# A change to a kernel

A Trainium2 kernel in raw Bass. Each change is traced through the code before it is run; then its result is given, and at the end why.

## The inputs

From the reference program:

~~~python
D_MODEL = 1024
BATCH = 1
SEQ = 512
DEPTH = 2
DN_HEADS = 4
DN_DK = 128
DN_DV = 128
DN_CONV = 4
DN_CHUNK = 64
DN_WIDTH = DN_HEADS * DN_DV
POOL_WINDOWS = (2, 4, 8, 16)
POOL_GROUP = 128
POOL_WIDTH = POOL_GROUP * len(POOL_WINDOWS)
SA_HEADS = 4
SA_HEAD_DIM = 128
SA_WIDTH = SA_HEADS * SA_HEAD_DIM
IDX_HEADS = 4
IDX_DIM = 64
TOPK_MAX = 256
Q_BLOCK = 128
ROPE_THETA = 10000.0
NORM_EPS = 1e-6
N_BRANCH = 3
BRANCH_WIDTH = 512
SPLIT_SIZES = (DN_WIDTH, DN_WIDTH, DN_WIDTH, DN_WIDTH, DN_HEADS, DN_HEADS,
               POOL_WIDTH, POOL_WIDTH,
               SA_WIDTH, SA_WIDTH, SA_WIDTH, SA_WIDTH, IDX_HEADS * IDX_DIM, IDX_DIM, IDX_HEADS,
               N_BRANCH * D_MODEL)
IN_WIDTH = sum(SPLIT_SIZES)
DEPTH_2 = 1
N_HEADS = 8
N_KV = 2
HEAD_DIM = 64
HPG = N_HEADS // N_KV
NSA_WIDTH = N_HEADS * HEAD_DIM
KV_WIDTH = N_KV * HEAD_DIM
ROPE_DIM = HEAD_DIM // 4
ROPE_THETA_2 = 500000.0
CMP_BLOCK = 32
CMP_STRIDE = 16
SLC_BLOCK = 64
N_SLC = 16
WINDOW = 512
def setup_inputs(seed=0):
    out = dict(first_inputs(seed))
    for name, value in second_inputs(seed + 1).items():
        if name != "x":
            out[name + "_2"] = value
    return out
def setup_inputs(seed=0):
    import zlib
    import numpy as np
    out = dict(_drawn_inputs(seed))
    spreads = {}
    factors = {'gate_b': 8.0,
     'dn_onorm': 5.524,
     'q_norm': 8.0,
     'k_norm': 8.0,
     'norm1_w_2': 8.0,
     'q_norm_w_2': 8.0,
     'k_norm_w_2': 21.816,
     'phi_k_pos_2': 64.0,
     'phi_v_pos_2': 194.68,
     'conv_b_2': 11.097,
     'lru_ba_2': 64.0,
     'lru_bx_2': 47.536,
     'norm2_w_2': 19.763}
    for name, (base, spread) in spreads.items():
        noise = np.random.default_rng([zlib.crc32(name.encode()), seed]).standard_normal(out[name].shape)
        drawn = base * np.exp(spread * noise) if base else spread * noise
        out[name] = jnp.asarray(drawn.astype(out[name].dtype))
    for name, factor in factors.items():
        out[name] = (out[name] * factor).astype(out[name].dtype)
    return out
~~~

## The kernel

This version passes the check below. Parts that the changes do not touch are left out, as marked.

~~~python
import math
from contextlib import ExitStack
import numpy as np
import concourse.bass as bass
from concourse import mybir
F32 = mybir.dt.float32
F32R = mybir.dt.float32r
ACT = mybir.ActivationFunctionType
ALU = mybir.AluOpType
AXX = mybir.AxisListType.X
T = 512
D = 1024
NK = 8
NEG = -1.0e30
MARK = -3.0e38
# ... lines 16 to 22 stand in the diff
RATES = (0.81, 0.764, 0.509, 0.8, 0.906)
def rows_and_gates():
    out = [("gate", 4)]
    for c in range(8):
        out += [("row", c), ("gate", 5 + 2 * c), ("gate", 6 + 2 * c)]
    return out + [("gate", j) for j in range(21, 24)]
def plan():
    out = []
    for l in range(2):
        out += [("gq", l, j) for j in range(4)]
# ... lines 33 to 36 left out
        out += [gate[i] if kind == "gate" else ("p", l, 3080 + 128 * i) for kind, i in rows_and_gates()]
# ... lines 38 to 64 left out
def pack_units(I):
# ... lines 66 to 72 left out
    for n, key in enumerate(keys):
        kind = key[0]
# ... lines 75 to 89 left out
        elif kind in ("gq", "oq", "q2q", "o2q", "f1q"):
# ... lines 91 to 115 left out
        self.at, self.parts, self.n = {}, [], 0
# ... lines 117 to 119 left out
        self.at[name] = (self.n, self.n + a.shape[1])
# ... lines 121 to 172 left out
    at, n = {}, 0
# ... lines 174 to 181 left out
        at[name] = (n, n + k)
        n += k
    return at, n
def pack_columns(I):
    at, n = column_names()
# ... lines 187 to 207 left out
    swapped = np.concatenate([np.arange(8, 16), np.arange(8), np.arange(16, 64)])
# ... lines 209 to 219 left out
    def then_inc(self, sem, n=1):
        return self
NOTHING = Nothing()
SHARED = {
# ... lines 224 to 230 left out
    "act_rows": "sum_hi qk_hi q2_hi k2_hi pl_p qk_sq qk_r q2_sq q2_r k2_sq k2_r conv_0 conv2_0 conv_th zc_a pl_a ga_a gelu_a rec_a",
    "act_attend": "sel_r sp_e ns_e cm_e gs_a",
    "act_compress": "cg_a ck_sq ck_r",
# ... lines 234 to 240 stand in the diff
    "dve_sums": "acc acc2 f_sq",
}
SEM_OF = {step: name for name, steps in SHARED.items() for step in steps.split()}
class Counts:
    def __init__(self, nc, stack):
        self.nc, self.stack, self.counting = nc, stack, True
        self.sems, self.n, self.value, self.used = {}, {}, {}, set()
    def sem(self, step):
        name = SEM_OF.get(step, step)
        if name not in self.sems:
            assert self.counting, name
            self.sems[name] = self.stack.enter_context(self.nc.semaphore("s_" + name))
        return self.sems[name]
    def turn(self, name, *key):
        self.sem(name)
        if self.counting:
            self.n[name] = self.n.get(name, 0) + 1
            assert (name, key) not in self.value, (name, key)
            self.value[(name, key)] = self.n[name]
    def sig(self, name, *key, by=1):
        s = self.sem(name)
        if not name.startswith("free"):
            of = SEM_OF.get(name, name)
            self.n[of] = self.n.get(of, 0) + by
            if self.counting:
                assert (name, key) not in self.value, (name, key)
                self.value[(name, key)] = self.n[of]
        if self.counting:
            assert (name, key) not in self.used, (name, key)
            self.used.add((name, key))
        assert (name, key) in self.value, (name, key)
        return s, by
    def dma(self, name, *key):
        return self.sig(name, *key, by=16)
    def at(self, name, *key):
        return (None, 0) if self.counting else (self.sem(name), self.value[(name, key)])
# ... lines 277 to 284 left out
    def wait_ge(self, sem, value):
        if self.e is not None and self.passed.get(sem.name, 0) < value:
            self.passed[sem.name] = value
            self.e.wait_ge(sem, value)
    def dma(self, out, in_):
        return NOTHING if self.e is None else self.e.dma_start(out, in_)
class Vec(Lane):
    def tt(self, out, a, b, op):
        return NOTHING if self.e is None else self.e.tensor_tensor(out, a, b, op)
# ... lines 294 to 300 left out
        return NOTHING if self.e is None else self.e.scalar_tensor_tensor(out=out, in0=a, scalar=s, in1=b, op0=op0, op1=op1)
# ... lines 302 to 339 left out
    def mm(self, out, lhsT, rhs, start, stop, share=False):
        return NOTHING if self.e is None else self.e.matmul(out, lhsT, rhs, start=start, stop=stop, skip_group_check=share)
# ... lines 342 to 347 left out
    for _ in main:
# ... lines 349 to 379 left out
def idle(n):
    for _ in range(n):
        yield
# ... lines 383 to 389 left out
def build(nc, units, consts, tabA, tabB, cols, poolw, lruw, phi1, phi2, x_in, x_out, cpack, apack, bpack):
# ... lines 391 to 394 left out
    names, _ = column_names()
    ctx = ExitStack()
    bk = Counts(nc, ctx)
    sig, dma, at, nth = bk.sig, bk.dma, bk.at, bk.nth
# ... lines 399 to 402 left out
    banks = [ctx.enter_context(nc.psum_tensor(f"bank{i}", [128, 512], F32)) for i in range(8)]
# ... lines 404 to 406 left out
    col = sb("col", [128, cols.shape[1]])
    colx = sb("colx", [128, 96])
    hh, hl = sb("hh", [128, 8, T], F32R), sb("hl", [128, 8, T], F32R)
# ... lines 410 to 412 left out
    tmp = [sb(f"tmp{i}", [128, T]) for i in range(4)]
    NS, AHEAD = 3, 3
    stage = [sb(f"st{i}", [128, U]) for i in range(NS)]
    wh = [sb(f"wh{i}", [128, U], F32R) for i in range(NS)]
    wl = [sb(f"wl{i}", [128, U], F32R) for i in range(NS)]
# ... lines 418 to 426 left out
    qk_d = nc.dram_tensor("qk", [128, 8, T], F32).ap()
# ... lines 428 to 432 left out
    xts = {"in": sb("xt_in", [128, 8, T], stack=xstack)}
    layer = []
    for l in range(2):
        L = Tiles()
# ... lines 437 to 439 left out
        L.yA = sb(f"yA{l}", [128, 4, T], stack=lay)
        L.bias3 = sb(f"bias{l}", [128, 256 + 384 + 512], stack=lay)
        L.wi = sb(f"wi{l}", [128, 4, 4], stack=lay)
        L.qi, L.ki = sb(f"qi{l}", [128, 2, T], stack=dn), sb(f"ki{l}", [128, T], stack=dn)
        L.rw = sb(f"rw{l}", [128, T], stack=dn)
        L.tpc = sb(f"tpc{l}", [128, 2, 4, 4], stack=dn)
        L.gcol = sb(f"gcol{l}", [128, 2, 4, 4], stack=dn)
        L.egl = sb(f"egl{l}", [128, 4, 4], stack=dn)
        L.qf, L.kf, L.vf = [sb(f"{n}f{l}", [128, 4, T], stack=dn) for n in "qkv"]
        L.hb2 = sb(f"hb{l}", [128, 24], stack=dn)
        L.aT = sb(f"aT{l}", [128, 4, 4, 128], stack=dtmp)
        L.lT = sb(f"lT{l}", [128, 4, 4, 128], stack=dtmp)
        L.kd = L.lT
        L.ik, L.iks = [L.lT[:, c, :, :].rearrange("p a b -> p (a b)") for c in range(2)]
        L.X0 = sb(f"X0{l}", [128, 4, 4, 128], stack=dtmp)
        L.vn, L.Sx = L.X0[:, 0, :, :], [L.X0[:, 1 + i, :, :] for i in range(2)]
        L.XT0 = sb(f"XT0{l}", [128, 4, 4, 128], stack=dtmp)
        L.Y = [sb(f"Y{e}{l}", [128, T], stack=dtmp) for e in range(2)]
        L.ER = sb(f"ER{l}", [128, 4, T], stack=dtmp)
        L.E, L.R = [L.ER[:, e, :] for e in range(2)], [L.ER[:, 2 + e, :] for e in range(2)]
        kv = sb(f"kv{l}", [128, 4, T], stack=dtmp)
        L.kb, L.vb = [kv[:, e, :] for e in range(2)], [kv[:, 2 + e, :] for e in range(2)]
        L.M, L.inv = kv[:, 0:2, :].rearrange("p a (j i) -> p (a j) i", i=32), kv[:, 2:4, :]
        L.X, L.XT = L.inv[:, 0, :].rearrange("p (i c) -> p i c", c=16), L.inv[:, 1, :].rearrange("p (c i) -> p c i", i=32)
        L.aa4 = L.E + L.R
        L.aa4k = [L.aT[:, c, :, :].rearrange("p a b -> p (a b)") for c in range(4)]
        L.m8s = sb(f"m8s{l}", [128, 8], stack=dtmp)
        L.scs = sb(f"scs{l}", [128, T], stack=dtmp)
        L.cdiag = sb(f"cdiag{l}", [128, 128], stack=dtmp)
        L.sqh, L.sql = [sb(f"{n}{l}", [128, T], F32R, stack=dtmp) for n in ("sqh", "sql")]
# ... lines 470 to 473 left out
        L.rwr = sb(f"rwr{l}", [128, T], F32R, stack=dr)
        sb(f"dr_small{l}", [128, 80], stack=dr)
        sb(f"dr_q{l}", [128, 4, T], stack=dr)
        L.kfr, L.vfr = [sb(f"{n}fr{l}", [128, 4, T], F32R, stack=dr) for n in "kv"]
        dr.close()
        lr = ExitStack()
        L.Lxr = [sb(f"Lxr{l}{i}", [128, T], F32R, stack=lr) for i in range(3)]
        lr.close()
        L.Lx = [sb(f"Lx{l}{i}", [128, T], stack=p3) for i in range(3)]
        L.qs, L.ks = [sb(f"{n}{l}", [128, 4, T], stack=p3) for n in ("qs", "ks")]
        sb(f"gapa{l}", [128, 80], stack=p3)
        L.acc = sb(f"acc{l}", [128, 8, T], stack=p3)
        L.cdg = sb(f"cdg{l}", [128, 128], stack=p3)
        L.pw = sb(f"pw{l}", [128, 4, 128], stack=p3)
        L.m8 = sb(f"m8{l}", [128, 16], stack=p3)
        L.st2 = sb(f"stat{l}", [128, 8], stack=p3)
        L.gt = [sb(f"gt{l}0", [128, T], stack=p3)]
        sb(f"gapy{l}", [128, 104], stack=p3)
        L.yh, L.yl = [sb(f"{n}{l}", [128, 4, T], F32R, stack=p3) for n in ("yh", "yl")]
        L.vs, L.zc = [sb(f"{n}{l}", [128, 4, T], stack=p3) for n in ("vs", "zc")]
        L.Px = sb(f"Px{l}", [128, 5 * 384], stack=p3)
# ... lines 495 to 497 left out
        L.mh, L.ml = [sb(f"{n}{l}", [128, 8, T], F32R, stack=p4) for n in ("mh", "ml")]
# ... lines 499 to 501 left out
        xts[l] = sb(f"xt{l}", [128, 8, T], stack=xstack)
    xstack.close()
    b2, comp, m3 = ExitStack(), ExitStack(), ExitStack()
    q2 = sb("q2", [128, 4, T], stack=b2)
    k2 = sb("k2", [128, 2, T], stack=b2)
# ... lines 507 to 514 left out
    oh, ol = [sb(n, [128, 8, T], F32R, stack=ov) for n in ("oh", "ol")]
# ... lines 516 to 562 left out
    def K(name, i=0, rows=slice(0, 128)):
        return col[rows, names[name][0] + i:names[name][0] + i + 1]
# ... lines 565 to 570 left out
    sq4 = lambda i: slice(128 * i, 128 * i + 128)
    R0, R1, R2, R3 = slice(0, 4), slice(32, 36), slice(64, 68), slice(96, 100)
    Q4 = [slice(32 * q, 32 * q + 32) for q in range(4)]
    order = [8 * n + m for n in (1, 0, 2) for m in range(8)]
    bias_at = (0, 0, 256, 640)
    norm_of = {"in": "norm0", 0: "norm1", "A": "nrmA", "B": "nrmB"}
    feeds = {"in": "n0", 0: "n1", "A": "nA", "B": "nB"}
    blocks4 = [(h, b) for h in range(4) for b in range(4)]
    heads2 = [(b, j, c, 2 if b < 2 else 1) for b in range(4) for j in range(2) for c in range(0, 4, 2 if b < 2 else 1)]
    ends2 = {n: (b, j) for n, (b, j, c, w) in enumerate(heads2) if c + w == 4}
    sC5 = sC.rearrange("p (g b c n) -> p g b c n", g=2, b=4, c=4)
# ... lines 582 to 588 stand in the diff
        return done(*key, k // 2) if k % 2 else at("pass", *key, k)
    def norm_sum(w):
        return banks[5] if w == "in" else nacc
    def row_tiles(c):
        return tmp[c % 2], pad[c % 2][:, 16:16 + T], (nacc, nr)[c % 2]
    def conv_tiles(c):
        return tmp[2 - 2 * (c % 2)], tmp[3 - 2 * (c % 2)]
# ... lines 596 to 599 left out
    tile_of = {what: i for i, what in enumerate(rows_and_gates())}
    def gate_bank(j):
        return tile_of["gate", j] % 2 if j >= 4 else j
    def row_bank(c):
        return tile_of["row", c] % 2
    def gate_key(l, j):
        return "p", l, 5452 + 1024 * (1, 0, 2)[j // 8] + 128 * (j % 8)
    def low(g, k):
        return at("hl_pool", g, k) if g[0] == "n" and k % 4 == 3 else at("hl", g, k)
    def merged(l, n, m):
        return at(f"free{m % 4}", "br", l, n, m) if n == 1 else at("acc", l, n, m)
    def tensor_program(e):
        pe = Ten(e)
        used, held = [0], [()] * 8
        def take(*key):
            n = used[0]
            assert keys[n] == key, (keys[n], key)
            used[0] += 1
            pe.wait_ge(*at("lo", n))
            return n
# ... lines 620 to 632 left out
        def tile(key, b, free, g):
            n = take(*key)
            o = bank(b, *free)
            for k in range(8):
                pe.wait_ge(*low(g, k))
                t = prod3(o, n, sq4(k), hh[:, k, :], hl[:, k, :], k == 0, k == 7)
                if k == 3:
                    yield
            t.then_inc(*sig("unit", n))
        def quad(key, frees, ready, xh, xl, after_k=None, then=None):
            start = 0
            if key == ("gq", 0):
                n, start = used[0], 1
                used[0] += 1
# ... lines 647 to 649 left out
                pe.wait_ge(*at("xh", "in", 0))
                for b in range(4):
                    pe.mm(banks[b][:], wh[n % NS][:, sq4(b)], xh[:, 0, :], True, False)
                pe.wait_ge(*ready(0))
                for b in range(4):
                    pe.mm(banks[b][:], wh[n % NS][:, sq4(b)], xl[:, 0, :], False, False)
                pe.wait_ge(*at("lo_first"))
# ... lines 657 to 666 stand in the diff
                        bank(b, *frees[b])
                    w = slice(512 * (k % 2) + 128 * b, 512 * (k % 2) + 128 * b + 128)
                    t = prod3(banks[b][:], n, w, xh[:, k, :], xl[:, k, :], k == 0, k == 7)
                    if k == 7 and b < 3:
                        t.then_inc(*sig("quad", *key, b))
                t.then_inc(*(sig("unit", n) if k % 2 else sig("pass", *key, k)))
                if k == after_k:
                    then()
        def norm(w, frees):
            def total():
# ... lines 677 to 680 left out
                else:
                    pe.wait_ge(*at("sum_lo", w))
                    summed(bank(7, "norm", w), onesr[:], tmpr[0][:], tmpr[1][:]).then_inc(*sig("norm_mm", w))
            quad(quads[w], frees, lambda k: at("xl", w, k), *raw[w], turn_of[w], total)
# ... lines 685 to 694 left out
        def proj(l):
            g = f"n{l}"
            def row(c):
                yield
                yield
                pe.wait_ge(*at("qk_lo", l, c))
                summed(bank(3, "qk_mean", l, c), meanr[:], layer[l].sqh[:], layer[l].sql[:]).then_inc(*sig("qk_mean", l, c))
# ... lines 702 to 1044 left out
        def nsa():
# ... lines 1046 to 1064 left out
            def turned(n):
                b, j, c, w = u[n]
                for g in range(2):
                    o = bank(5 + g, "ns_p", n, g)
                    pe.wait_ge(*at("ns_n", n, g))
                    for i in range(b + 1):
                        for k in range(w):
                            x = 128 * (b + 1) * k + 128 * i
                            t = pe.tr(o[:, sq4(w * i + k)], Ln2r[2 * (n % 2) + g][:, x:x + 128], identr[:])
                    t.then_inc(*sig("ns_t", n, g))
# ... lines 1075 to 1109 left out
        def merge3():
            for mp in range(4):
                n = take("nup", mp)
                for j in range(2):
# ... lines 1114 to 1118 left out
                    t.then_inc(*(sig("nup", m) if j == 0 else sig("unit", n)))
        def ffn():
            for half in range(2):
# ... lines 1122 to 1124 left out
                for m in range(8):
                    o = bank(m % 4, "f2", half, m)
                    for jj in range(2):
# ... lines 1128 to 1131 left out
                        t.then_inc(*sig("unit", n))
# ... lines 1133 to 1145 left out
        for _ in proj2():
# ... lines 1147 to 1153 left out
    def scalar_program(e):
        ac = Act(e)
        used, split = [0], [0]
        def ahead(n):
            while split[0] < min(n, n_units):
                u = split[0]
                split[0] += 1
                ac.wait_ge(*at(f"st{u % NS}", u))
                if u >= NS:
                    ac.wait_ge(*at("unit", u - NS))
                ac.cp(wh[u % NS][:], stage[u % NS][:]).then_inc(*sig("hi", u))
        def take(*key):
            n = used[0]
            assert keys[n] == key, (keys[n], key)
            used[0] += 1
            ahead(n + AHEAD)
        def tile(key):
            take(*key)
            yield
# ... lines 1173 to 1176 left out
        def raw_high(w, k):
            ac.act(raw[w][0][:, k, :], xts[w][:, k, :], ACT.Identity, K(norm_of[w], k), 0.0).then_inc(*sig("xh", w, k))
        def square(w, k):
            x = xts[w][:, k, :]
            if k == 0:
                ac.act(norm_sum(w)[:], x, ACT.Square, D ** -0.5).then_inc(*sig("sq", w, 0))
            else:
                if k > 4:
                    ac.wait_ge(*at("nacc", w, k - 4))
                ac.act(tmp[k % 4][:], x, ACT.Square, D ** -0.5).then_inc(*sig("sq", w, k))
        def norm(w):
            key, g = quads[w], feeds[w]
            rooted, split_k = False, 0
            if w != "in":
                ac.wait_ge(*at("nacc", w, 7))
                ac.cp(tmpr[0][:], nacc[:]).then_inc(*sig("sum_hi", w))
            for j in range(5):
                if j < 4:
# ... lines 1195 to 1201 stand in the diff
                    ac.act(banks[7][:], nr[:], ACT.Exp, -0.5).then_inc(*sig("nrb", w))
                    ac.act(nr[:], nr[:], ACT.Exp, -0.5).then_inc(*sig("nr", w))
                    rooted = True
                while rooted and split_k < 2 * j:
# ... lines 1206 to 1208 left out
                    ac.cp(hh[:, k, :], tmp[k % 4][:]).then_inc(*sig("hh", g, k))
                    split_k += 1
            ahead(used[0] + AHEAD)
        def halve(g, out, acc, m):
            ac.act(out[:, m, :], acc[:, m, :], ACT.Copy, 0.5).then_inc(*sig("hh", g, m))
        def gate(l, j):
            n, m, g, b = (1, 0, 2)[j // 8], j % 8, gate_at(j), gate_bank(j)
            bias = layer[l].hb2[:, 8 * n + m:8 * n + m + 1]
            if j < 4:
                ac.wait_ge(*at(f"free{j}", "gate", l, j))
                ac.act(tmp[g][:], tmp[g][:], ACT.Tanh, 0.5, bias).then_inc(*sig("gate0", l, j))
            else:
                ac.act(tmp[g][:], banks[b][:], ACT.Tanh, 0.5, bias).then_inc(*sig(f"free{b}", "gate", l, j))
        def front1(l):
            L = layer[l]
# ... lines 1224 to 1227 left out
            for c in range(12):
# ... lines 1229 to 1234 left out
                else:
                    ac.wait_ge(*at("conv_v", l, c - 2, 4))
# ... lines 1237 to 1245 left out
                if c >= 4:
                    f, h = c // 4 - 1, c % 4
                    ac.wait_ge(*at("conv_v", l, c - 4, 4))
                    ac.act((L.aa4, L.aa4k)[f][h][:], (L.qf, L.kf)[f][:, h, :], ACT.Square, 0.5).then_inc(*sig("dn_sq", l, f, h))
        def proj(l):
            def index_q(c):
                x = row_tiles(c)[0]
                if c == 0:
                    ac.wait_ge(*at("conv_v", l, 11, 4))
# ... lines 1255 to 1257 left out
            def row(c):
                b, (x, _, x2) = row_bank(c), row_tiles(c)
                ac.wait_ge(*done("p", l, 3080 + 128 * c))
                if c < 2:
                    ac.wait_ge(*at("qi", l, c))
                else:
                    ac.wait_ge(*at(f"spill{c % 2}", "qk", l, c - 2))
                ac.cp(x[:], banks[b][:]).then_inc(*sig(f"free{b}", "qk", l, c))
                ac.wait_ge(*at(f"free{b}", "qk", l, c))
                ac.act(x2[:], x[:], ACT.Square).then_inc(*sig("qk_sq", l, c))
                if c > 0:
                    ac.wait_ge(*at("qk_mean", l, c - 1))
                ac.act(layer[l].sqh[:], x[:], ACT.Square).then_inc(*sig("qk_hi", l, c))
                yield
                yield
                ac.wait_ge(*at("qk_mean", l, c))
                rnorm(x2[:], banks[3][:], 3, ("qk_mean", l, c), "qk_r", l, c)
                yield
            def gate_of(j):
                ac.wait_ge(*done(*gate_key(l, j)))
                ac.wait_ge(*(at("conv_v", l, 11, 4) if j < 6 else at(f"spill{gate_at(j)}", "gate", l, j - 2)))
# ... lines 1279 to 1627 left out
        def nsa():
# ... lines 1629 to 1633 left out
            for n in range(len(u) + 3):
# ... lines 1635 to 1642 left out
                if 2 <= n <= len(u) + 1:
                    b, j, c, w = u[n - 2]
                    if n == 2:
                        ac.wait_ge(*at("ol", 7))
# ... lines 1647 to 1674 left out
        def squares_high(half, j):
            ac.wait_ge(*at("f_sq", half, j))
            ac.wait_ge(*(done("f2", 1, 7) if half == 1 else done("f1q", 3)))
            ac.cp(fh[:, j, :], tmp[j % 4][:]).then_inc(*sig("fh", half, j))
        def ffn():
            for half in range(2):
                for j in range(16):
                    r = tmp[j % 4]
# ... lines 1683 to 1695 left out
                        ac.dma(x_out[:, m, :], xt2[:, m, :]).then_inc(*dma("out", m))
            ac.wait_ge(*nth("out", 16 * 8))
        ac.tables()
# ... lines 1699 to 1718 stand in the diff
            weave(proj(l), (delta(l), RATES[0]), (select(l), RATES[1]))
            weave(front3(l), (sparse(l), RATES[2]))
            ac.wait_ge(*done("br", l, 0, 3))
            ac.wait_ge(*at("free7", "C", l, 3))
            pair(l, 2, 3, layer[l].zc[:, 3, :])
            for _ in merge(l, 2):
                pass
            out(("o", l), l)
        lam = col[:, names["lam"][0]:names["lam"][1]]
# ... lines 1728 to 1732 left out
        norm("A")
        for _ in proj2():
# ... lines 1735 to 1738 left out
        out(("o2",), "B")
        norm("B")
        ffn()
    def vector_program(e):
        dv = Vec(e)
        def low_half(out, src, high, feed, k):
            dv.wait_ge(*at("hh", feed, k))
            dv.tt(out, src, high.bitcast(F32), ALU.subtract).then_inc(*sig("hl", feed, k))
        def square(w, k):
            if k > 0:
# ... lines 1749 to 1752 left out
                dv.tt(nacc[:] if k == 7 else a[:], a[:], tmp[k % 4][:], ALU.add).then_inc(*sig("nacc", w, k))
        def raw_low(w, k):
            dv.wait_ge(*at("xh", w, k))
            dv.stt(raw[w][1][:, k, :], xts[w][:, k, :], K(norm_of[w], k), raw[w][0][:, k, :].bitcast(F32), ALU.mult, ALU.subtract).then_inc(*sig("xl", w, k))
        def norm(w):
            x, g = xts[w], feeds[w]
            if w != "in":
                dv.wait_ge(*at("sum_hi", w))
                dv.tt(tmpr[1][:], nacc[:], tmpr[0][:].bitcast(F32), ALU.subtract).then_inc(*sig("sum_lo", w))
            dv.wait_ge(*at("nrb", w))
            for k in range(9):
                if k < 8:
                    if k >= 4:
                        dv.wait_ge(*at("hh", g, k - 4))
                        dv.wait_ge(*low(g, k - 4))
                    dv.stt(tmp[k % 4][:], x[:, k, :], K(norm_of[w], k), banks[7][:], ALU.mult, ALU.mult).then_inc(*sig("hb", w, k))
# ... lines 1769 to 1771 left out
        def halve(g, low, high, acc, m):
            dv.wait_ge(*at("hh", g, m))
            dv.stt(low[:, m, :], acc[:, m, :], 0.5, high[:, m, :].bitcast(F32), ALU.mult, ALU.subtract).then_inc(*sig("hl", g, m))
        def rope(out, src, rotated, s1, cos, sin, free, name, *key):
            dv.tt(s1, rotated, sin, ALU.mult).then_inc(*sig(*free))
            dv.tt(out, src, cos, ALU.mult).then_inc(*sig("rope", name, *key))
            dv.wait_ge(*at(*free))
            dv.wait_ge(*at("rope", name, *key))
            dv.tt(out, out, s1, ALU.add).then_inc(*sig(name, *key))
        def index(out, x, xs, swapped, name, *key):
            dv.wait_ge(*swapped)
            dv.tt(out, x[:], TA("cosI"), ALU.mult).then_inc(*sig("rope", name, *key, 0))
            dv.tt(xs, xs, TA("sinI"), ALU.mult).then_inc(*sig("rope", name, *key, 1))
            dv.wait_ge(*at("rope", name, *key, 1))
            dv.tt(out, out, xs, ALU.add).then_inc(*sig(name, *key))
        def front1(l):
            L = layer[l]
            a, b = names[f"gateb{l}"]
            dv.ts(L.hb2[:], col[:, a:b], 0.5, ALU.mult).then_inc(*sig("hb2", l))
            for j in range(4):
                dv.wait_ge(*low(f"n{l}", 7 - j))
                dv.wait_ge(*quad_done(j, "gq", l))
                dv.tt(tmp[3 - j][:], banks[j][:], nr[:], ALU.mult).then_inc(*sig(f"free{j}", "gate", l, j))
            dv.set(L.rw[:], 0.0).then_inc(*sig("rw0", l))
            def small(c):
# ... lines 1797 to 1803 left out
                if c == 5:
                    dv.wait_ge(*at("tab", "A"))
                    index(L.ki[:], L.ik, L.iks, at("swapik", l, 4), "ki", l)
            for c in range(12):
# ... lines 1808 to 1810 left out
                for i in range(1, 4):
                    if i > 1:
                        dv.wait_ge(*at("conv_v", l, c, i - 1))
                    t = dv.stt(cv[:, i:T], banks[b][:, 0:T - i], K(f"conv{l}", 4 * c + 3 - i), cv[:, i:T], ALU.mult, ALU.add)
                    t.then_inc(*(sig("conv_v", l, c, i) if i < 3 else sig(f"free{b}", "conv", l, c)))
                small(c)
                dv.wait_ge(*at("conv_th", l, c))
                dv.stt((L.qf, L.kf, L.vf)[c // 4][:, c % 4, :], th[:], 1.0, cv[:], ALU.add, ALU.mult).then_inc(*sig("conv_v", l, c, 4))
        def proj(l):
            L = layer[l]
# ... lines 1821 to 1823 left out
            dv.wait_ge(*at("tab", "A"))
            def index_q(c):
                x, xs, _ = row_tiles(c)
                yield
                yield
                index(L.qi[:, c, :], x, xs, at(f"swap{c}", "iq", l, 96), "qi", l, c)
            def row(c):
# ... lines 1831 to 1839 stand in the diff
                yield
                dv.wait_ge(*at("qk_n", l, c, 1))
                dv.tt(x[:], x[:], xs, ALU.add).then_inc(*sig("qk_n", l, c, 2))
                dv.wait_ge(*at("qk_n", l, c, 2))
                dv.wait_ge(*at("qk_r", l, c))
                dv.tt(x[:], x[:], x2[:], ALU.mult).then_inc(*sig("qk_o", l, c))
            def jobs():
                for c in range(2):
                    yield idle(1), index_q(c)
                for kind, i in rows_and_gates():
                    yield idle(1), row(i) if kind == "row" else idle(1)
            yield from lagged(jobs())
        def delta(l):
            L, aa4 = layer[l], layer[l].aa4
# ... lines 1854 to 1883 left out
            dv.tt(L.gcol[:, 1, :, :], f4(banks[5][:, 0:16]), gc, ALU.subtract).then_inc(*sig("free5", "gl", l))
# ... lines 1885 to 2076 left out
        def split(l, n, c, src):
            L = layer[l]
            dv.wait_ge(*at("yh", l, n, c))
            dv.tt(L.yl[:, c, :], src, L.yh[:, c, :].bitcast(F32), ALU.subtract).then_inc(*sig("yl", l, n, c))
# ... lines 2081 to 2124 left out
        def out(key, l):
            w = "A" if l == 1 else l
            for m in range(8):
                x = xts[w][:, m, :]
                dv.wait_ge(*(quad_done(m, key[0] + "q", *key[1:]) if m < 4 else done(*key, m)))
                dv.wait_ge(*at("x_in", l))
# ... lines 2131 to 2137 left out
            dv.stt(x, x, wcol, a, ALU.mult, ALU.mult).then_inc(*sig(name, *key))
        def proj2():
            dv.wait_ge(*at("tab", "B"))
# ... lines 2141 to 2150 stand in the diff
                yield
                dv.wait_ge(*at(*name, 1))
                dv.tt(out, out, x, ALU.add).then_inc(*sig(*name, 2))
                dv.wait_ge(*at(*name, 2))
                dv.wait_ge(*root)
                dv.tt(out, out, a, ALU.mult).then_inc(*sig(*last))
# ... lines 2157 to 2167 stand in the diff
            yield from lagged(jobs())
            for j in range(3):
                if j < 2:
# ... lines 2171 to 2176 left out
        def windows(j):
            a, b = names[("posk", "posv")[j]]
            pos = col[:, a:b]
# ... lines 2180 to 2207 left out
        def lru():
            def recurrence(c):
                xc, g2, b = xcs[c % 2], tmp[(2 * c + 1) % 4], gelu_bank(c)
                dv.wait_ge(*at("gelu_a", c, 2))
                if c > 0:
                    dv.wait_ge(*at("rec_v", c - 1, 5))
                dv.stt(gy[:], g2[:], 1.0, banks[b][:], ALU.add, ALU.mult).then_inc(*sig(f"free{b}", "g1", c))
                dv.wait_ge(*at("free3", "ii", c))
                dv.stt(ii[:], ii[:], 1.0, xc[:], ALU.add, ALU.mult).then_inc(*sig("rec_v", c, 0))
                yield
                dv.wait_ge(*at("rec_a", c, 2))
                dv.stt(rr[:], xc[:], 1.0, rr[:], ALU.add, ALU.mult).then_inc(*sig("rec_v", c, 1))
                dv.wait_ge(*at("rec_v", c, 1))
                dv.ts(rr[:], rr[:], 1e-18, ALU.max).then_inc(*sig("rec_v", c, 2))
                yield
                dv.wait_ge(*at("rec_a", c, 4))
                dv.stt(ii[:], ii[:], 0.5, rr[:], ALU.mult, ALU.mult).then_inc(*sig("rec_v", c, 3))
                dv.wait_ge(*at("rec_v", c, 3))
                dv.scan(xc[:], aa[:], ii[:], 0.0).then_inc(*sig("rec_v", c, 4))
                dv.wait_ge(*at("rec_v", c, 4))
                dv.stt(xc[:], xc[:], 0.5, gy[:], ALU.mult, ALU.mult).then_inc(*sig("rec_v", c, 5))
                yield
            prev = iter(())
            for c in range(8):
# ... lines 2232 to 2235 left out
                for i in range(1, 4):
                    if i > 1:
                        dv.wait_ge(*at("conv2", c, i - 1))
                    t = dv.stt(xc[:, i:T], banks[0][:, 0:T - i], K("conv2", 4 * c + 3 - i), xc[:, i:T], ALU.mult, ALU.add)
                    t.then_inc(*(sig("conv2", c, i) if i < 3 else sig("free0", "xc", c)))
# ... lines 2241 to 2244 left out
                dv.stt(g2[:], g2[:], 1.0 / 0.044715, banks[b][:], ALU.add, ALU.mult).then_inc(*sig("gelu", c, 2))
# ... lines 2246 to 2262 left out
        def nsa():
# ... lines 2264 to 2316 left out
            for c in range(4):
                dv.wait_ge(*at("yh2", c))
                dv.tt(yl2[:, c, :], onT[:, c, :], yh2[:, c, :].bitcast(F32), ALU.subtract).then_inc(*sig("yl2", c))
# ... lines 2320 to 2332 left out
        def squares_low(half, j):
            dv.wait_ge(*at("fh", half, j))
            dv.tt(fl[:, j, :], tmp[j % 4][:], fh[:, j, :].bitcast(F32), ALU.subtract).then_inc(*sig("fl", half, j))
        def ffn():
            for half in range(2):
                for j in range(16):
                    r = tmp[j % 4]
                    if half == 0 and j < 4:
                        dv.wait_ge(*low("nB", 4 + j))
# ... lines 2342 to 2357 left out
        dv.ts(onesr[:], zero[:, 0:128], 1.0, ALU.add)
        dv.ts(meanr[:], zero[:, 0:128], 1.0 / 128.0, ALU.add)
        for g, r in enumerate(G2):
# ... lines 2361 to 2373 stand in the diff
            L = layer[l]
            norm(("in", 0)[l])
            front1(l)
            weave(proj(l), (delta(l), RATES[0]), (select(l), RATES[1]))
            weave(front3(l), (sparse(l), RATES[2]))
            split(l, 2, 3, layer[l].zc[:, 3, :])
            for _ in merge(l, 2):
                pass
            out(("o", l), l)
        lam = col[:, names["lam"][0]:names["lam"][1]]
        ba, bx = [col[:, names[n][0]:names[n][1]] for n in ("ba", "bx")]
# ... lines 2385 to 2397 left out
        dv.wait_ge(*at("hb", "A", 7))
        for a in (q2, k2):
# ... lines 2400 to 2402 left out
        for _ in proj2():
# ... lines 2404 to 2407 left out
        out(("o2",), "B")
        norm("B")
        ffn()
    def pool_program(e):
        gp = Vec(e)
        used, split = [0], [0]
        def ahead(n):
            while split[0] < min(n, n_units):
                u = split[0]
                split[0] += 1
# ... lines 2418 to 2423 stand in the diff
                used[0] += 1
                ahead(used[0] - 1 + AHEAD)
        def tile():
            take()
# ... lines 2428 to 2441 stand in the diff
            for a in (L.X0, L.XT0):
                gp.wait_ge(*at("quad", "gq", l, 0))
                gp.set(a[:], 0.0).then_inc(*sig("x_zero", l, a is L.XT0))
            yield from idle(8)
            for n in range(5):
                if n > 0:
                    h = n - 1
                    gp.wait_ge(*at("h_eg", l, h))
                    gp.wait_ge(*at("h_kk", l, h))
                    gp.tt(L.qf[:, h, :], L.qf[:, h, :], L.Y[h % 2][:], ALU.mult).then_inc(*sig("h_qg", l, h))
                yield
        def lru():
            def parts(c):
                xc = xcs[c % 2]
                gp.wait_ge(*at("rec_v", c, 5))
                gp.cp(oh[:, c, :], xc[:]).then_inc(*sig("oh", c))
                gp.wait_ge(*at("oh", c))
                gp.tt(ol[:, c, :], xc[:], oh[:, c, :].bitcast(F32), ALU.subtract).then_inc(*sig("ol", c))
            for c in range(8):
# ... lines 2461 to 2463 left out
                if c == 1:
                    gp.wait_ge(*at("kz0"))
                    gp.set(vcz[:], 0.0).then_inc(*sig("vcz0"))
                    gp.set(sC, 0.0).then_inc(*sig("sC0"))
# ... lines 2468 to 2472 left out
        gp.wait_ge(*at("hi_first"))
        gp.tt(wl[0][:, 0:half], stage[0][:, 0:half], wh[0][:, 0:half].bitcast(F32), ALU.subtract).then_inc(*sig("lo_first"))
        gp.wait_ge(*at("hi", 0))
        gp.tt(wl[0][:, half:U], stage[0][:, half:U], wh[0][:, half:U].bitcast(F32), ALU.subtract).then_inc(*sig("lo", 0))
        split[0] = 1
# ... lines 2478 to 2490 stand in the diff
        take(60)
    def sync_program(e):
        sp = Lane(e)
        used, loaded = [0], [0]
        def feed(n):
            while loaded[0] < min(n, n_units):
                u = loaded[0]
                loaded[0] += 1
                if u >= NS:
                    sp.wait_ge(*at("lo", u - NS))
                sp.dma(stage[u % NS][:], units[u]).then_inc(*dma(f"st{u % NS}", u))
        def take(count=1):
            for _ in range(count):
                used[0] += 1
                feed(used[0] - 1 + AHEAD + NS)
        def tile():
            take()
            yield
        def proj(l):
            def swap(out, x, n, name, *key):
# ... lines 2511 to 2513 left out
            def index_q(c):
                x, xs, _ = row_tiles(c)
# ... lines 2516 to 2518 left out
            def row(c):
                x, xs, _ = row_tiles(c)
                sp.wait_ge(*at(f"free{row_bank(c)}", "qk", l, c))
                swap(xs, x, 64, f"swap{c % 2}", "qk", l, c)
                yield from idle(7)
                sp.wait_ge(*at("qk_o", l, c))
                sp.dma(qk_d[:, c, :], row_tiles(c)[0][:]).then_inc(*dma(f"spill{c % 2}", "qk", l, c))
            def gate(j):
                sp.wait_ge(*at(f"free{gate_bank(j)}", "gate", l, j))
                sp.dma(gates_d[order[j]], tmp[gate_at(j)][:]).then_inc(*dma(f"spill{gate_at(j)}", "gate", l, j))
# ... lines 2529 to 2533 left out
                    yield tile(), row(i) if kind == "row" else gate(i)
# ... lines 2535 to 2565 left out
        def gates(l, i):
            if i < 24:
# ... lines 2568 to 2570 left out
                sp.dma(layer[l].gt[i % 3][:], gates_d[order[i]]).then_inc(*dma(f"gt{i % 3}", l, i))
# ... lines 2572 to 2578 left out
        def proj2():
            for c in range(4):
                sp.wait_ge(*at(f"free{c}", "q2", c))
# ... lines 2582 to 2588 left out
            def key(j):
                sp.wait_ge(*at(f"free{6 + j}", "k2", j))
# ... lines 2591 to 2616 left out
        def lru():
# ... lines 2618 to 2624 left out
                    sp.wait_ge(*at("lru_mm", c))
                    sp.dma(lw[c % 2][:], lruw[:, :, c + 2, :]).then_inc(*dma(f"lw{c % 2}", c + 2))
                yield
            take()
# ... lines 2629 to 2642 stand in the diff
            take(4)
            take()
            for j in range(4):
                sp.wait_ge(*at("gate0", l, j))
                sp.dma(gates_d[order[j]], tmp[3 - j][:]).then_inc(*dma(f"spill{3 - j}", "gate", l, j))
            sp.dma(L.cdiag[:], cd_d[:, 384:512]).then_inc(*dma("cdiag", l))
            take(2)
            if l == 0:
                sp.dma(tabs[:, 0:apack.n], tabA).then_inc(*dma("tab", "A"))
# ... lines 2652 to 2661 left out
            for g in range(2):
                sp.wait_ge(*at(f"spill{g}", "qk", l, 6 + g))
# ... lines 2664 to 2671 left out
            for n in range(3):
                for mp in range(4):
# ... lines 2674 to 2676 left out
                    if (n, mp) == (2, 0):
# ... lines 2678 to 2680 left out
                        sp.dma(xts[l][:], (x_in, scratch)[l]).then_inc(*dma("x_in", l))
            take(8)
            sp.wait_ge(*at("free7", "x", l, 7))
            sp.dma(scratch, xts[l][:]).then_inc(*dma("kept_x", l))
        sp.dma(tabs[:, 0:bpack.n], tabB).then_inc(*dma("tab", "B"))
        take(4)
        sp.wait_ge(*at("kz0"))
        for _ in proj2():
# ... lines 2689 to 2693 left out
        sp.dma(xt2[:], scratch).then_inc(*dma("x_in", "B"))
# ... lines 2695 to 2701 left out
    with nc.Block() as block:
        @block.sync
        def _(e):
            sync_program(e)
        @block.tensor
        def _(e):
            tensor_program(e)
        @block.vector
        def _(e):
            vector_program(e)
        @block.scalar
        def _(e):
            scalar_program(e)
        @block.gpsimd
        def _(e):
# ... lines 2717 to 2742 left out
~~~

## The check

Each version is built for the chip and then run in the instruction-level simulator with its race detector on. The run must end, and the outputs must be finite and agree with the reference within bounds. A version can fail by a data race, a semaphore race, a deadlock, NaN or inf, wrong values, a read of memory that it has not written, or a refusal by the build. The simulator fills memory that was never written with NaN and refuses most reads of bytes that still belong to an earlier tile.

## Change 1, to the kernel above

~~~diff
--- before.py
+++ after.py
@@ -16,7 +16,7 @@
 EPS = 1e-6
 U = 1024
 INVERSE, BACK = 21, 11
-WARM = 4
+WARM = 3
 CUTS = (4, 8, 11, 14, 17, 21, 25)
 SELECT = (8, 12, 3)
 KEPT = (0, 1, 2, 3, 6, 7)
@@ -234,7 +234,7 @@
     "pool_zero": "vcz0 sC0",
     "dve_small": "exact colx identr rw0 hb2 small_v hn gcol lam kz0 gs",
     "dve_heads": "h_e h_n h_k vn0 sc_e inv",
-    "dve_rows": "sum_lo qk_lo q2_lo k2_lo qi ki qk_n qk_o q2_n q2r k2_n k2r rope conv_v conv2 gelu rec_v",
+    "dve_rows": "sum_lo qi ki qk_n qk_o q2_n q2r k2_n k2r rope conv_v conv2 gelu rec_v",
     "dve_attend": "top sel sp_r sp_n ns_r ns_n cm_v cm_n",
     "dve_pool": "pl_v pl_m pl_u pl_z yAg",
     "dve_compress": "cz cg ck_n kcr",
@@ -582,7 +582,7 @@
     sC3 = sC.rearrange("p (h n) -> p h n", n=32)[:, :, 0:31]
     G2 = [slice(0, 64), slice(64, 128)]
     quads = {"in": ("gq", 0), 0: ("gq", 1), "A": ("q2q",), "B": ("f1q",)}
-    turn_of = {"in": 5, 0: 1, "A": 1, "B": 1}
+    turn_of = {"in": 4, 0: 1, "A": 1, "B": 1}
     def quad_done(b, *key):
         return done(*key, 3) if b == 3 else at("quad", *key, b)
     def pass_done(k, *key):
@@ -657,10 +657,29 @@
                 for b in range(4):
                     t = pe.mm(banks[b][:], wl[n % NS][:, sq4(b)], xh[:, 0, :], False, False)
                 t.then_inc(*sig("pass", *key, 0))
-                pe.wait_ge(*at("lo", n))
             for k in range(start, 8):
-                if k % 2 == 0:
+                if key == ("gq", 0) and k == 2:
+                    n = used[0]
+                    used[0] += 1
+                    pe.wait_ge(*at("lo_half"))
+                elif k % 2 == 0:
                     n = take(*key, k // 2)
+                if key == ("gq", 0) and k == 3:
+                    pe.wait_ge(*at("lo", n))
+                if key == ("gq", 0) and k == 1:
+                    w = [slice(512 + 128 * b, 640 + 128 * b) for b in range(4)]
+                    pe.wait_ge(*at("hi", n))
+                    pe.wait_ge(*at("xh", "in", 1))
+                    for b in range(4):
+                        pe.mm(banks[b][:], wh[n % NS][:, w[b]], xh[:, 1, :], False, False)
+                    pe.wait_ge(*ready(1))
+                    for b in range(4):
+                        pe.mm(banks[b][:], wh[n % NS][:, w[b]], xl[:, 1, :], False, False)
+                    pe.wait_ge(*at("lo", n))
+                    for b in range(4):
+                        t = pe.mm(banks[b][:], wl[n % NS][:, w[b]], xh[:, 1, :], False, False)
+                    t.then_inc(*sig("unit", n))
+                    continue
                 pe.wait_ge(*ready(k))
                 for b in range(4):
                     if k == 0:
@@ -1195,7 +1214,7 @@
                     take(*key, j)
                 else:
                     ahead(used[0] + AHEAD - 1)
-                if not rooted and 2 * j > turn_of[w]:
+                if not rooted and 2 * j >= turn_of[w]:
                     ac.wait_ge(*at("norm_mm", w))
                     ac.act(nr[:], banks[7][:], ACT.Ln, 1.0, eps).then_inc(*sig("free7", "norm", w))
                     ac.wait_ge(*at("free7", "norm", w))
@@ -1699,20 +1718,21 @@
         half = U // 2
         ac.wait_ge(*at("first0"))
         ac.cp(wh[0][:, 0:half], stage[0][:, 0:half]).then_inc(*sig("hi_first"))
-        ac.wait_ge(*at("col"))
+        ac.wait_ge(*at("norm_col"))
         for k in range(8):
-            ac.wait_ge(*at(f"x{k}", "in"))
+            ac.wait_ge(*at(f"x{k - k % 2 if k > 1 else k}", "in"))
             raw_high("in", k)
             if k == 0:
                 ac.wait_ge(*at("first1"))
                 ac.cp(wh[0][:, half:U], stage[0][:, half:U]).then_inc(*sig("hi", 0))
                 split[0] = 1
+            if k in (1, 3):
+                ahead(2 + k // 3)
             if k > 0:
                 square("in", k - 1)
-            if k in (1, 4):
-                ahead(2 + k // 4)
         square("in", 7)
         ac.wait_ge(*at("consts"))
+        ac.wait_ge(*at("col"))
         for l in range(2):
             norm(("in", 0)[l])
             front1(l)
@@ -1831,9 +1851,8 @@
                 x, xs, x2 = row_tiles(c)
                 w = "q" if c < 4 else "k"
                 yield
-                dv.wait_ge(*at("qk_hi", l, c))
-                dv.tt(L.sql[:], x2[:], L.sqh[:].bitcast(F32), ALU.subtract).then_inc(*sig("qk_lo", l, c))
                 dv.wait_ge(*at(f"swap{c % 2}", "qk", l, c, 64))
+                dv.wait_ge(*at("qk_sq", l, c))
                 dv.stt(x[:], x[:], K(f"{w}n{l}"), TA("cosA"), ALU.mult, ALU.mult).then_inc(*sig("qk_n", l, c, 0))
                 dv.stt(xs, xs, K(f"{w}swap{l}"), TA("sinA"), ALU.mult, ALU.mult).then_inc(*sig("qk_n", l, c, 1))
                 yield
@@ -2141,10 +2160,9 @@
             for c in range(4):
                 dv.wait_ge(*quad_done(c, "q2q"))
                 dv.tt(lt[c][:], banks[c][:], nr[:], ALU.mult).then_inc(*sig(f"free{c}", "q2", c))
-            def turned(out, x, w, ws, cos, sin, a, name, swapped, squared, root, last, low, high, lo):
+            def turned(out, x, w, ws, cos, sin, a, name, swapped, squared, root, last):
+                dv.wait_ge(*swapped)
                 dv.wait_ge(*squared)
-                dv.tt(low, a, high.bitcast(F32), ALU.subtract).then_inc(*sig(*lo))
-                dv.wait_ge(*swapped)
                 dv.stt(x, x, w, cos, ALU.mult, ALU.mult).then_inc(*sig(*name, 0))
                 dv.stt(out, out, ws, sin, ALU.mult, ALU.mult).then_inc(*sig(*name, 1))
                 yield
@@ -2157,11 +2175,11 @@
             def query(c):
                 yield
                 yield from turned(q2[:, c, :], lt[c][:], K("qn2"), K("qswap2"), TB("cos"), TB("sin"), tmp[c % 2][:],
-                                  ("q2_n", c), at("swapq", 72), at("q2_hi", c), at("q2_r", c), ("q2r", c), ol[:, c, :], oh[:, c, :], ("q2_lo", c))
+                                  ("q2_n", c), at("swapq", 72), at("q2_sq", c), at("q2_r", c), ("q2r", c))
             def key(j):
                 yield
                 yield from turned(k2[:, j, :], onT[:, j, :], K("kn2", 1 + j), K("kswap2", 1 + j), TB("cos"), TB("sin"), tmp[2 + j][:],
-                                  ("k2_n", j), at(f"swapk{j}", 72), at("k2_hi", j), at("k2_r", j), ("k2r", j), ol[:, 4 + j, :], oh[:, 4 + j, :], ("k2_lo", j))
+                                  ("k2_n", j), at(f"swapk{j}", 72), at("k2_sq", j), at("k2_r", j), ("k2r", j))
             def jobs():
                 for j in range(4):
                     yield idle(1), both(query(j), idle(1) if j < 2 else key(j - 2))
@@ -2361,13 +2379,14 @@
             for f, c in enumerate(G2):
                 t = dv.ts(blkr[r, c], zero[r, c], float(f == g), ALU.add)
         t.then_inc(*sig("exact"))
-        dv.wait_ge(*at("col"))
+        dv.wait_ge(*at("norm_col"))
         for k in range(8):
             raw_low("in", k)
             if k > 0:
                 square("in", k - 1)
         square("in", 7)
         dv.wait_ge(*at("consts"))
+        dv.wait_ge(*at("col"))
         dv.set(colx[:], 0.0).then_inc(*sig("colx"))
         dv.cp(identr[:], ident).then_inc(*sig("identr"))
         for l in range(2):
@@ -2418,6 +2437,8 @@
                 gp.wait_ge(*at("hi", u))
                 for c in (slice(0, U // 2), slice(U // 2, U)):
                     t = gp.tt(wl[u % NS][:, c], stage[u % NS][:, c], wh[u % NS][:, c].bitcast(F32), ALU.subtract)
+                    if u == 1 and c.start == 0:
+                        t.then_inc(*sig("lo_half"))
                 t.then_inc(*sig("lo", u))
         def take(count=1):
             for _ in range(count):
@@ -2428,14 +2449,16 @@
             yield
         def norm(w):
             g = feeds[w]
-            last = max(4, turn_of[w] + 1) // 2 + 1
-            for j in range(5):
-                if j < 4:
-                    take()
-                for k in (3, 7):
-                    if j == (last if k == 3 else 4):
-                        gp.wait_ge(*at("hh", g, k))
-                        gp.tt(hl[:, k, :], tmp[3][:], hh[:, k, :].bitcast(F32), ALU.subtract).then_inc(*sig("hl_pool", g, k))
+            def low_part(k):
+                gp.wait_ge(*at("hh", g, k))
+                gp.tt(hl[:, k, :], tmp[3][:], hh[:, k, :].bitcast(F32), ALU.subtract).then_inc(*sig("hl_pool", g, k))
+            for j in range(4):
+                if j == 3 and w == "in":
+                    low_part(3)
+                take()
+                if j == 3 and w != "in":
+                    low_part(3)
+            low_part(7)
             ahead(used[0] + AHEAD)
         def delta(l):
             L = layer[l]
@@ -2478,13 +2501,29 @@
         for l in range(2):
             norm(("in", 0)[l])
             take(13)
+            def row(c):
+                x2 = row_tiles(c)[2]
+                yield
+                gp.wait_ge(*at("qk_hi", l, c))
+                gp.tt(layer[l].sql[:], x2[:], layer[l].sqh[:].bitcast(F32), ALU.subtract).then_inc(*sig("qk_lo", l, c))
+                yield
             def jobs():
-                for _ in range(30):
+                for c in range(2):
                     yield tile(), idle(1)
+                for kind, i in rows_and_gates():
+                    yield tile(), row(i) if kind == "row" else idle(1)
             weave(lagged(jobs()), (delta(l), RATES[0]))
             take(4 + 4 + 12 + 12 + 8)
         norm("A")
-        take(4 + 3)
+        def low_squares(c):
+            for name, n, i, a in (("q2", c, c, tmp[c % 2]), ("k2", c - 2, 2 + c, tmp[c])):
+                if n >= 0:
+                    gp.wait_ge(*at(f"{name}_hi", n))
+                    gp.tt(ol[:, i, :], a[:], oh[:, i, :].bitcast(F32), ALU.subtract).then_inc(*sig(f"{name}_lo", n))
+        for c in range(4):
+            take()
+            low_squares(c)
+        take(3)
         lru()
         take(13 + 8 + 4 + 8)
         norm("B")
@@ -2629,14 +2668,18 @@
             yield from idle(3)
         half = U // 2
         sp.dma(stage[0][:, 0:half], units[0][:, 0:half]).then_inc(*dma("first0"))
-        sp.dma(col[:], cols).then_inc(*dma("col"))
-        for k in range(8):
-            sp.dma(xts["in"][:, k, :], x_in[:, k, :]).then_inc(*dma(f"x{k}", "in"))
+        a, b = names["norm0"]
+        for k in (0, 1, 2, 4, 6):
+            c = slice(k, k + 1 if k < 2 else k + 2)
+            sp.dma(xts["in"][:, c, :], x_in[:, c, :]).then_inc(*dma(f"x{k}", "in"))
             if k == 0:
+                sp.dma(col[:, a:b], cols[:, a:b]).then_inc(*dma("norm_col"))
                 sp.dma(stage[0][:, half:U], units[0][:, half:U]).then_inc(*dma("first1"))
                 loaded[0] = 1
-            if k in (1, 3):
+            if k in (1, 2):
                 feed(loaded[0] + 1)
+        assert a == 0
+        sp.dma(col[:, b:], cols[:, b:]).then_inc(*dma("col"))
         sp.dma(cst[:], consts[:, 0:n_cst]).then_inc(*dma("consts"))
         for l in range(2):
             L = layer[l]
~~~

### Trace

1. Hunks in order.
- `WARM` goes 4 to 3; its use is not printed.
- `qk_lo`, `q2_lo` and `k2_lo` leave the shared `dve_rows` semaphore.
- `turn_of["in"]` goes 5 to 4.
- PE `quad` gets a special k=1 for `("gq", 0)`, with k=2 on `lo_half` and k=3 on `lo`.
- Scalar `norm` uses `2 * j >= turn_of[w]`.
- Scalar prologue uses `norm_col`, paired x loads and an earlier `ahead`; `col` is waited on later.
- Vector `row` drops the `qk_hi` wait and the `sql` subtract, and waits on `qk_sq`.
- `turned` drops its low part; its `squared` argument becomes `q2_sq`/`k2_sq`.
- Vector prologue uses `norm_col`.
- Pool gets `lo_half`, a reordered `low_part`, `row(c)` writing `sql`, and `low_squares` writing `ol`.
- Sync splits the `col` load and pairs the x loads.

2. PE start, by hand. Unit 0: `n = 0`, used 1. k=1 waits `hi` 0, `xh` 1, `xl` 1 and `lo` 0, uses columns 512+128b to 640+128b of `wh[0]` and `wl[0]`, then signals `unit` 0. The products are wh·xh, wh·xl and wl·xh, all with start False, so they accumulate on k=0. k=2: `n = 1`, used 2, wait `lo_half`. k=3: wait `lo` 1. k=4: `take("gq", 0, 2)` with n=2, matching its key. `continue` skips the generic wait, products and increment, which k=1 has done itself, and the `after_k` test, and that is now k=4. The indices agree.

3. Does `lo_half` cover what k=2 reads? k=2 reads columns 0 to 511 of `wh[1]` and `wl[1]`. Pool's u=1, `c.start == 0` instruction writes that half of `wl[1]` after `gp.wait_ge(*at("hi", u))`, so both operands are complete behind the increment. It is emitted once, under one key, so the `used` assertion holds.

4. Loads. Sync issues x0, x1, x2 (2 and 3), x4 and x6. Scalar's expression gives 0, 1, 2, 2, 4, 4, 6, 6, and every name exists. `feed` loads unit 1 at k=1 and unit 2 at k=2; Scalar's `ahead(2)` at k=1 and `ahead(3)` at k=3 find them coming. `raw_high` and `raw_low` read only `norm0` columns, waited on through `norm_col`; the rest of `col` is a disjoint range, waited on before `norm`. `assert a == 0` depends on unprinted column order; since `norm_col` covers a to b and the rest starts at b, it is a sensible guard.

5. Can the earlier turn deadlock? Scalar's units to 2 are already split before j=0, j=1 splits unit 3, j=2 unit 4 (needs `unit` 1), then waits `norm_mm`. PE reaches it after k=4, needing `lo` 2, which Pool makes in its first `take`. Scalar then makes `hh` 0 to 3. Pool at j=3 waits `hh` 3, already made at Scalar's j=2, and gives `hl_pool` 3. Vector's k=7 needs that through `low(g, 3)`. Scalar's j=3 unit 5 waits `unit` 2, which PE finishes at k=5. `low_part(7)` comes last. No cycle. For the other norms the turn is 1, so j=1 under both comparisons, and Pool still does `take` then part 3 at j=3.

6. Pool's `row(c)`: it reads x2 and `sqh`, and writes `sql`. It waits `qk_hi` c, on `act_rows`, whose count is above `qk_sq` c, so both squares are finished. PE's earlier read of `sql` is `qk_mean` c-1, which Scalar waits for before `qk_hi` c. The later overwrite of x2 by `rnorm` waits `qk_mean` c, which waits `qk_lo` c. The new writer is fully ordered.

7. What went with the removed Vector wait on `qk_hi`? Scalar row(c) issues `ac.act(x2[:], x[:], ACT.Square)` with `qk_sq`, then, for c > 0 after a wait on `qk_mean` c-1, `ac.act(layer[l].sqh[:], x[:], ACT.Square)` with `qk_hi`. The second activation also reads x. Vector then writes x in place: `dv.stt(x[:], x[:], K(f"{w}n{l}"), TA("cosA"), ...)`.
Old order: `qk_hi` c before that write. New order: `swap{c % 2}` and `qk_sq` c only.

8. Take c=0, x=`tmp[0]`. Let `qk_sq` be value v on `act_rows`; the next increment there is `qk_hi` at v+1. Vector's new wait passes at v, while the second activation may still be reading `tmp[0]`. The swap does not help: Sync waits `free{row_bank(c)}` for the copy into x, before either square, and calls `swap`. So neither wait follows the `qk_hi` read.
Middle trip c=4, x=`tmp[0]`: Scalar may even stall on `qk_mean` 3 between v and v+1. Vector's previous row waited `qk_r` 3, which puts `qk_mean` 3 in the past but says nothing about the activation after it. Last trip c=7, x=`tmp[1]`: the same.

9. Could another wait close it? `qk_lo` c would imply `qk_hi` c, but only PE waits for it. Vector's `qk_r` c wait comes after the write to x. Woven `delta` or `select` steps on Vector might wait on a Scalar step issued after `qk_hi`; those lines are left out. The weave would have to supply such a wait in the short gap before each of eight rows in two layers, and no printed row line does. Timing favours the read (a swap DMA carries about 2 µs of fixed cost by the DMA page of the Trainium skill), so values probably stay right, but elapsed time is not an ordering edge.

10. `turned` has the same exchange: `q2_sq`/`k2_sq` replace `q2_hi`/`k2_hi` before `dv.stt(x, x, w, cos, ...)`. Scalar's lines for proj2 are not printed, so whether `oh` is squared from x after `q2_sq` cannot be read; it is a possible second instance.

11. `low_squares`: c=0,1 handle q2 only; c=2,3 add k2 0,1 from `tmp[2]`, `tmp[3]`, matching `tmp[2 + j]`; `ol` columns 0 to 3, 4, 5 match the old ones. Removing the three names from `dve_rows` gives each a single Pool writer, so no mixed increments arise. Named semaphores grow by five and shrink by three (x3, x5, x7); the total cannot be formed.

12. Weighing: startup, weight splitting and Pool's new work hold on the printed lines. The fault met first is in `proj(0)`: Vector's in-place write to x is unordered with Scalar's `qk_hi` read of x. The forecast is a race-detector report of a write against a read in SBUF. The remaining doubt is an unseen woven wait that orders every row.

Verdict before the run: it fails with a data race (chance of passing: 10 in 100).

### Result

The version failed with a data race.

~~~text
RaceCondition: Single-core race (core 0)
WRITE(tmp0) without proper synchronization with prior op READ(tmp0) which is Activation instruction #103, but this WRITE is only synchronized with Activation instructions through #102.
Prior Instruction I-14325 : ACT Activation out=[dt.float32r@sqh0_set:[[512, 128], [1, 512]]] in=[dt.float32@tmp0_set:[[512, 128], [1, 512]], 0, 1, 0] func=ActivationFunctionType.Square  update:S[s_act_rows]++1
Current Instruction I-11038 : DVE TensorScalarPtr wait:S[s_act_rows]>=25 out=[dt.float32@tmp0_set:[[512, 128], [1, 512]]] in=[dt.float32@tmp0_set:[[512, 128], [1, 512]], dt.float32@col_set+87:[[302, 128], [1, 1]], dt.float32@tabs_set:[[2048, 128], [1, 512]]] op0=AluOpType.mult reverse0=False op1=AluOpType.mult reverse1=False apply_transpose=False is_tensor_scalar_addr=False is_scalar_tensor_tensor=True is_tensor_tensor_scan=False negate_second_output=False  update:S[s_dve_rows]++1
~~~

## Trying a fix

Steps 7 and 8 found this: #103 is the `qk_hi` square of `tmp0` into `sqh0`, #102 likely `qk_sq`, and Vector's write waits only for `s_act_rows` at 25. Waiting for `qk_hi` supplies the missing edge; step 10's `q2_sq` and `k2_sq` are likely the same slip.

~~~diff
--- before.py
+++ after.py
@@ -1853,5 +1853,5 @@
                 yield
                 dv.wait_ge(*at(f"swap{c % 2}", "qk", l, c, 64))
-                dv.wait_ge(*at("qk_sq", l, c))
+                dv.wait_ge(*at("qk_hi", l, c))
                 dv.stt(x[:], x[:], K(f"{w}n{l}"), TA("cosA"), ALU.mult, ALU.mult).then_inc(*sig("qk_n", l, c, 0))
                 dv.stt(xs, xs, K(f"{w}swap{l}"), TA("sinA"), ALU.mult, ALU.mult).then_inc(*sig("qk_n", l, c, 1))
@@ -2176,9 +2176,9 @@
                 yield
                 yield from turned(q2[:, c, :], lt[c][:], K("qn2"), K("qswap2"), TB("cos"), TB("sin"), tmp[c % 2][:],
-                                  ("q2_n", c), at("swapq", 72), at("q2_sq", c), at("q2_r", c), ("q2r", c))
+                                  ("q2_n", c), at("swapq", 72), at("q2_hi", c), at("q2_r", c), ("q2r", c))
             def key(j):
                 yield
                 yield from turned(k2[:, j, :], onT[:, j, :], K("kn2", 1 + j), K("kswap2", 1 + j), TB("cos"), TB("sin"), tmp[2 + j][:],
-                                  ("k2_n", j), at(f"swapk{j}", 72), at("k2_sq", j), at("k2_r", j), ("k2r", j))
+                                  ("k2_n", j), at(f"swapk{j}", 72), at("k2_hi", j), at("k2_r", j), ("k2r", j))
             def jobs():
                 for j in range(4):
~~~

Each in-place write on Vector now follows the later square, and the subtractions stay on Pool. No semaphore or tile is added, and the earlier kernel waited on the same counts before these writes, so a new cycle is unlikely. The doubt is a second fault behind the first: Pool's `low_squares` and woven `row` run among left-out Scalar and Tensor lines. A pass is more likely than not. Chance of passing: 77 in 100.

The patched version passed the check.

The run confirms that the patched version passes in the simulator, the one place where it ran (not on a chip). Waiting for `qk_hi` cures the reported fault and keeps the subtract on Pool; Vector gives up the overlap with the second square. The `q2_hi` and `k2_hi` hunks rest on left-out Scalar lines, as the cause's "likely" says, and no run tested them alone. The printed code shows no further place to mend.

## Why change 1 failed

A wait covers only the increments up to its value, as the message shows. Before the change, Vector's `qk_hi` wait, placed for the `sql` subtract, also kept the in-place write behind both reads of x. The Trainium skill's page "Trainium Architecture — The Big Picture" calls unsynchronised concurrent access to the same memory a real hazard. A chip could square values already overwritten, though the swap DMA's delay likely hides it; not run.

The trace in hindsight. The verdict and its forecast were right; steps 7 and 8 decided it. Step 8's "Vector's previous row waited `qk_r` 3" rests on the left-out body of `lagged`, and step 9 rests on unseen woven lines; the message settles that no other wait protected the reported row, which `sqh0` places in layer 0 and which is likely row 0. Step 8's two remarks on c=4 cannot both hold. Scalar's row 3 waits for `qk_mean` 3 before it signals `qk_r` 3. If that comes before row 4's squares, no stall on `qk_mean` 3 is left between them; if it comes after them, a wait for `qk_r` 3, which is on `act_rows` too, also covers `qk_hi` 4. The argument for c=0 does not need either remark. Step 10's second instance stays likely but unshown: the failing run stopped before it, and the patched version's pass does not tell whether its two hunks there were needed. That version keeps the startup, weight-split and Pool changes, which supports steps 2 to 6 and 11 in the simulator.

To carry over. When an instruction moves to another engine and takes its wait along, list every access that this wait ordered before the instructions that stay behind. Here some wait before the in-place write must cover the last earlier read of x, which signals `qk_hi`; a wait for `qk_sq` stops one increment short of it.
